# A change to a kernel

A Trainium2 kernel in raw Bass. Each change is traced through the code before it is run; then its result is given, and at the end why.

## The inputs

From the reference program:

~~~python
D_MODEL = 2048
BATCH = 1
SEQ = 256
DEPTH = 1
DEC_BATCH = 8
DEC_SEQ = 4
PAST_LEN = 256
PAGE_SIZE = 128
D_MIX = D_MODEL
CONV_CH = D_MIX // 2
CONV_W = 31
N_HEADS = 8
HEAD_DIM = (D_MIX - CONV_CH) // N_HEADS
ATT_W = N_HEADS * HEAD_DIM
ROT_DIM = HEAD_DIM // 4
ROPE_THETA = 500000.0
WINDOWS = (128, 512, 2048)
DILATIONS = (1, 4, 16)
Q_BLOCK = 128
WIN_MAX = max(WINDOWS)
ATT_SCALE = HEAD_DIM ** -0.5
IN_COLS = 2 * CONV_CH + 3 * ATT_W
N_ADA = 6
PEER_HEADS = 8
PEER_NKEYS = 128
PEER_DK = 128
PEER_TOPK = 16
N_EXPERTS = PEER_NKEYS * PEER_NKEYS
TOK_BLOCK = 128
EPS = 1e-6
kernel_name = 'hymba_conformer_dilated_peer_decode_step'
_drawn_inputs = setup_inputs
def setup_inputs(seed: int = 0) -> dict:
    key = jax.random.key(seed)
    ks = jax.random.split(key, 24)
    def nrm(k, shape, scale):
        return jax.random.normal(k, shape, jnp.float32) * scale
    lw = min(WIN_MAX, PAST_LEN)
    return {
        'x_prompt': nrm(ks[0], (BATCH, SEQ, D_MODEL), 1.0),
        'x_sample': nrm(ks[1], (DEC_BATCH, DEC_SEQ, D_MODEL), 1.0),
        'cache_k': nrm(ks[2], (DEPTH, DEC_BATCH, lw, N_HEADS, HEAD_DIM), 1.0),
        'cache_v': nrm(ks[3], (DEPTH, DEC_BATCH, lw, N_HEADS, HEAD_DIM), 1.0),
        'state_conv': nrm(ks[4], (DEPTH, DEC_BATCH, CONV_W - 1, CONV_CH), 0.5),
        'c_prompt': nrm(ks[5], (BATCH, D_MODEL), 1.0),
        'c_sample': nrm(ks[6], (DEC_BATCH, D_MODEL), 1.0),
        'w_ada': nrm(ks[7], (DEPTH, D_MODEL, N_ADA * D_MODEL), 0.1 * D_MODEL ** -0.5),
        'b_ada': nrm(ks[8], (DEPTH, N_ADA * D_MODEL), 0.01),
        'norm1_g': 1.0 + nrm(ks[9], (DEPTH, D_MODEL), 0.02),
        'w_in': nrm(ks[10], (DEPTH, D_MODEL, IN_COLS), D_MODEL ** -0.5),
        'conv_w': nrm(ks[11], (DEPTH, CONV_W, CONV_CH), CONV_W ** -0.5),
        'conv_b': nrm(ks[12], (DEPTH, CONV_CH), 0.01),
        'conv_ln_g': 1.0 + nrm(ks[13], (DEPTH, CONV_CH), 0.02),
        'conv_ln_b': nrm(ks[14], (DEPTH, CONV_CH), 0.01),
        'attn_out_g': 1.0 + nrm(ks[15], (DEPTH, N_HEADS, HEAD_DIM), 0.02),
        'w_out': nrm(ks[16], (DEPTH, D_MIX, D_MODEL), D_MIX ** -0.5),
        'norm2_g': 1.0 + nrm(ks[17], (DEPTH, D_MODEL), 0.02),
        'peer_wq': nrm(ks[18], (DEPTH, D_MODEL, PEER_HEADS * 2 * PEER_DK), D_MODEL ** -0.5),
        'peer_keys': nrm(ks[19], (DEPTH, PEER_HEADS, 2, PEER_NKEYS, PEER_DK), PEER_DK ** -0.5),
        'peer_u': nrm(ks[20], (DEPTH, N_EXPERTS, D_MODEL), D_MODEL ** -0.5),
        'peer_v': nrm(ks[21], (DEPTH, N_EXPERTS, D_MODEL), PEER_HEADS ** -0.5),
        'final_g': 1.0 + nrm(ks[22], (D_MODEL,), 0.02),
    }
def setup_inputs(seed=0):
    import zlib
    import numpy as np
    out = dict(_drawn_inputs(seed))
    spreads = {}
    factors = {'conv_b': 3.907,
     'conv_ln_g': 25.892,
     'conv_ln_b': 52.957,
     'final_g': 22.194,
     'attn_out_g': 18.397,
     'norm2_g': 14.639}
    for name, (base, spread) in spreads.items():
        noise = np.random.default_rng([zlib.crc32(name.encode()), seed]).standard_normal(out[name].shape)
        drawn = base * np.exp(spread * noise) if base else spread * noise
        out[name] = jnp.asarray(drawn.astype(out[name].dtype))
    for name, factor in factors.items():
        out[name] = (out[name] * factor).astype(out[name].dtype)
    return out
~~~

## The kernel

This version passes the check below. Parts that the changes do not touch are left out, as marked.

~~~python
from contextlib import ExitStack
import concourse.bass as bass
from concourse import mybir
F32 = mybir.dt.float32
F32R = mybir.dt.float32r
BF16 = mybir.dt.bfloat16
U32 = mybir.dt.uint32
ALU = mybir.AluOpType
ACT = mybir.ActivationFunctionType
AX_X = mybir.AxisListType.X
P = 128
D = 2048
KC = D // P
# ... lines 14 to 30 left out
SCALE = float(E) ** -0.5
EPS = 1e-6
N_ADA = 6
TOPK = 16
NK = 128
TB = 16
ND = 192
NGT = T - ND
TBLKS = ND // TB
GI = 8
NG = NK // GI
PP = GI // 2
AHEAD = 2 * GI
AHEAD_TOPK = 12
TOPK_ROWS = (0, 16, 32)
PAIRS = 16 + 7 * 8 + 8
NEG = -3.0e38
UNIT = 1024
TOK_TILES = ((0, 128), (128, 128), (256, 32))
TOPK_HEADS = (8, 8, 2)
ADA_TILES = N_ADA * D // 512
ADA_FIRST = 8
ADA_MID = 8
ADA_MIXER = 4
ADA_BEFORE = ADA_FIRST + ADA_MID
LATE_AT_QUAD = (1, 1, 1, 2, 1, 2, 2, 0)
LATE_SLOTS = 12
LATE_ENDS = (0, 2, 3, 4, 5)
LATE_TAKEN = (3, 4, 6, 7)
MID_QUAD = 2
Q_GLU = 0
Q_QKV = Q_GLU + CT
Q_OUT = Q_QKV + 12
Q_WQ = Q_OUT + KC // 2
Q_PEER = Q_WQ + KC // 2
CW = 32
KV_PAIRS = 3 * H // 2
G_GROUPS = ND // 8
AHEAD_BESIDE_G = KC * (AHEAD - AHEAD_TOPK)
# ... lines 70 to 76 stand in the diff
def spreads_at(n):
    return [t for t in range(NGT) if spread_unit(t) == n]
def tokens_at(n):
    return [t for t in range(NGT) if token_unit(t) == n]
def batches_at(n, delay):
    return [i for i in range(NGT // 8) if spread_unit(8 * i + 7) + delay == n]
# ... lines 83 to 93 stand in the diff
CACHE_SLOT = list(range(16)) + [0, 1, 2, 3, 4, 5, 6, 7, 12, 13, 14, 15, 10, 11, 2, 3]
V_G1, V_G2, V_GF = 0, 16, 32
V_LNG, V_LNB, V_CB, V_AG = 48, 56, 64, 72
V_CW = 80
V_ADA = V_CW + CT * CONV_W
V_N = V_ADA + N_ADA * KC
K_ID, K_ONE, K_IOTA, K_SEL, K_IO16 = 0, 128, 256, 384, 394
K_EPS = 410
K_HEAD = 411
K_N = K_HEAD + 2 * H - 1
M_P, M_S, M_RC, M_RS, M_PERM = 0, 384, 672, 960, 1248
M_N = M_PERM + P
def layer_kernel(nc, xT_d, cT_d, glu0_d, w_ada_d, w_in_d, w_out_d, w_q_d, keys_d, u_d, v_d, u_rows, v_rows, ck_d, cv_d,
                 vecs_d, consts_d, masks_d, y_d, k_out, v_out, conv_out):
    spill_d = nc.dram_tensor("x1_spill", [P, KC * T], F32).ap()
    gates_d = nc.dram_tensor("gates", [TBLKS, P, NK * TB], F32).ap()
    base = [16512]
    def at(name, shape, dt, offset):
        return nc.alloc_sbuf_tensor_at(name, shape, dt, offset=offset)
    def sb(name, shape, dt=F32):
        n = 4
        for s in shape[1:]:
            n *= s
        t = at(name, shape, dt, base[0])
        base[0] += (n + 63) // 64 * 64
        return t
    raw_two = [sb(f"raw_two{b}", [P, 2 * UNIT]) for b in range(4)]
    raw = [raw_two[s // 2][:, UNIT * (s % 2):UNIT * (s % 2 + 1)] for s in range(8)]
    lo = [at(f"lo{s}", [P, UNIT], F32R, 16512 + 4 * UNIT * s) for s in range(8)]
    hi = [sb(f"hi{s}", [P, UNIT], F32R) for s in range(4)]
    act_hi_at = base[0]
    act_hl = sb("act_hl", [P, KC, 2, T], F32R)
    act_hi, act_lo = act_hl[:, :, 0, :], act_hl[:, :, 1, :]
    x_at = base[0]
    xT = sb("xT", [P, KC, T])
    mods_at = base[0]
    mods = sb("mods", [P, N_ADA * KC, NC])
    vecs = sb("vecs", [P, V_N])
    consts = sb("consts", [P, K_N])
# ... lines 133 to 210 left out
    ug = [at(f"ug{b}", [P, D], F32, peer + 51584 + 8192 * b) for b in range(2)]
# ... lines 212 to 240 left out
    with ExitStack() as ctx:
        def sem(name):
            return ctx.enter_context(nc.semaphore(name))
        zb = ctx.enter_context(nc.psum_tensor("zb", [P, 4, 512], F32))
        vb = ctx.enter_context(nc.psum_tensor("vb", [P, 4, 512], F32))
# ... lines 246 to 343 left out
        g2_out = [sem(f"g2_out{b}") for b in range(2)]
        gates_in = [sem(f"gates_in{b}") for b in range(2)]
        first_kept = sem("first_kept")
        z_sum = sem("z_sum")
        gelu_done = sem("gelu_done")
        w_mid = sem("w_mid")
        w_hi_done = sem("w_hi_done")
        w_ready = sem("w_ready")
        vb_free = sem("vb_free")
        hs_turned = sem("hs_turned")
        hs_copied = sem("hs_copied")
        hs_split = sem("hs_split")
        twice_ready = sem("twice_ready")
        spread = sem("spread")
        ys_kept = sem("ys_kept")
        idx_ready = sem("idx_ready")
        ug_in = [sem(f"ug_in{b}") for b in range(2)]
        vg_in = [sem(f"vg_in{b}") for b in range(2)]
        dots_done = sem("dots_done")
        hid_gelu = sem("hid_gelu")
        w_s_ready = sem("w_s_ready")
        w_col_ready = sem("w_col_ready")
        token_used = sem("token_used")
        ys_copied = sem("ys_copied")
        ys_turned = sem("ys_turned")
        x1_in = sem("x1_in")
        x2_ready = sem("x2_ready")
        fin_scaled = sem("fin_scaled")
        sq_added = sem("sq_added")
        y_ready = sem("y_ready")
        y_out = sem("y_out")
        dve_step = sem("dve_step")
        block = ctx.enter_context(nc.Block())
        def late_here(k):
            return tile_here[k] if k < 8 else late_in[k - 8]
        def late_loads(k):
            return len(range(k, 8 * (ADA_TILES - ADA_BEFORE), LATE_SLOTS))
        def ahead_slot(u):
            if u >= 2 * AHEAD - 4:
# ... lines 383 to 391 stand in the diff
            odd = q % 2 if odd is None else odd
            if not isinstance(q, int) or 4 * q + 2 * two > 2:
                sp.wait_ge(unit_used, 4 * q + 2 * two - 2)
            if isinstance(q, int) and q == Q_OUT + 1:
                sp.wait_ge(cache_used, (18, 32)[two])
            if isinstance(q, int) and Q_PEER <= q < Q_PEER + 2:
                sp.wait_ge(ahead_used, (0, 24)[q - Q_PEER] + 2 * two + 2)
            sp.dma_start(raw_two[2 * odd + two][:, :], src).then_inc(raw_in[2 * odd + two], 16)
        def split_hi(act, q, s):
            act.wait_ge(raw_in[2 * (q % 2) + s // 2], 16 * (q // 2) + 16)
            act.wait_ge(unit_used, 4 * q + s + 1)
            if q == Q_OUT:
                act.wait_ge(cache_used, 21 + s)
            if q == Q_PEER:
                act.wait_ge(ahead_used, 2 * AHEAD - 12 + s + 1)
            act.activation(hi[s][:, :], raw[4 * (q % 2) + s], ACT.Copy).then_inc(hi_ready, 1)
        def split_lo(dve, q, s):
            dve.wait_ge(hi_ready, 4 * q + s + 1)
            dve.tensor_tensor(lo[4 * (q % 2) + s][:, :], raw[4 * (q % 2) + s], hi[s][:, :].bitcast(F32), ALU.subtract) \
                .then_inc(lo_ready, 1)
        def open_unit(pe, q0, half, s, tile):
            if half == 0:
                pe.wait_ge(z_free, tile + s + 1)
            pe.wait_ge(lo_ready, 4 * (q0 + half) + s + 5)
            for j in range(8):
                k = 8 * half + j
                w_h, w_l = hi[s][:, j * P:(j + 1) * P], lo[4 * half + s][:, j * P:(j + 1) * P]
                pe.matmul(zb[:, s, 0:T], w_h, act_hi[:, k, :], start=(k == 0), stop=False)
                pe.matmul(zb[:, s, 0:T], w_h, act_lo[:, k, :], start=False, stop=False)
                last = pe.matmul(zb[:, s, 0:T], w_l, act_hi[:, k, :], start=False, stop=(k == KC - 1))
            last.then_inc(unit_used, 1)
        def open_quarter(pe, q0, s, quarter, tile):
            if quarter == 0:
                pe.wait_ge(z_free, tile + s + 1)
                pe.wait_ge(lo_ready, 4 * q0 + s + 5)
            for j in range(4 * quarter, 4 * quarter + 4):
                w_h, w_l = hi[s][:, j * P:(j + 1) * P], lo[s][:, j * P:(j + 1) * P]
                pe.matmul(zb[:, s, 0:T], w_h, act_hi[:, j, :], start=(j == 0), stop=False)
# ... lines 430 to 447 left out
        def project(pe, q, parity, tile, after=None):
# ... lines 449 to 463 left out
        def _(sp):
# ... lines 465 to 489 left out
            def load_late(h):
                for i in range(4 * h, 4 * h + 4):
# ... lines 492 to 494 left out
                    elif k < 2:
                        sp.wait_ge(h_half, 4)
                    elif k < 6:
                        sp.wait_ge(cache_used, 28)
                    elif k < 11:
# ... lines 500 to 524 left out
            for u in range(2 * AHEAD):
# ... lines 526 to 528 left out
                elif u < 12:
# ... lines 530 to 546 left out
            for pp in range(2, PP):
                load_u(Q_PEER + 8 + pp, GI * 2 + 2 * pp)
            with sp.Fori(2, NG - 1) as g:
# ... lines 550 to 552 left out
                for pp in range(1, PP):
                    load_u(q + 4 + pp, GI * g + GI + 2 * pp, pp % 2)
            load_v(Q_PEER + NK - 12, NG - 1)
        @block.gpsimd
        def _(pool):
# ... lines 558 to 608 left out
            pool.dma_start(v_out, qkvT[:, 2 * H:3 * H, :]).then_inc(v_out_done, 16)
            pool.wait_ge(s_score, 1)
            spread_q(1)
            for n in range(20, 32):
                load_cache(n)
            pool.wait_ge(h_split, 2)
            pool.dma_start(keysT[:, :, :], keys_d).then_inc(keys_in, 16)
            pool.wait_ge(h_split, 3)
            pool.dma_start(spill_d, xT[:, :, :].rearrange("p k t -> p (k t)")).then_inc(spilled, 16)
            for i in range(6):
                if i == 4:
                    pool.wait_ge(hs_turned, 1)
                tokens = hF[:, :, ND + NT * i:ND + NT * i + NT]
                pool.tensor_copy(twice[i][:, :, :, :], tokens.unsqueeze(2).to_broadcast([P, KC, 2, NT])) \
                    .then_inc(twice_ready, 1)
            def gather(dst, rows_d, t, done):
                pool.indirect_dma_start(out=dst[:, :], out_offset=None, in_=rows_d,
                                        in_offset=bass.IndirectOffsetOnAxis(ap=idx[:, t:t + 1], axis=0)) \
                    .then_inc(done, 16)
            def load_gates(g):
                src = gates_d[:, :, GI * TB * g:GI * TB * (g + 1)].rearrange("b p x -> p b x")
                pool.dma_start(Gb[g % 2][:, :, :], src).then_inc(gates_in[g % 2], 16)
            def keep_block(blk):
                pool.wait_ge(g_copied, 2 * blk + 4)
                b = (blk + 1) % 2
                pool.dma_start(gates_d[blk], stage[b][:, :, :].rearrange("p i t -> p (i t)")).then_inc(g2_out[b], 16)
            pool.wait_ge(picks_copied, 3 * 3)
            for g in range(G_GROUPS):
                pool.wait_ge(g_ready, g + 1)
                for t in range(8 - ON_POOL, 8):
                    c = 8 * g + t
                    last = pool.tensor_scalar(one1[g % 2][:, t, :], iota, i1T[:, c:c + 1], gT[:, c:c + 1],
                                              ALU.is_equal, ALU.mult)
                last.then_inc(one_pool_ready, 1)
                if g % 2 and g > 2:
                    keep_block(g // 2 - 1)
            keep_block(TBLKS - 1)
            for b in range(2):
# ... lines 647 to 666 stand in the diff
                        gather(vg[t], v_rows, t, vg_in[t])
                    for t in spreads_at(n):
                        if t + 2 < NGT:
                            pool.wait_ge(dots_done, t + 1)
                            gather(ug[t % 2], u_rows, t + 2, ug_in[t % 2])
                    for t in tokens_at(n):
                        if t + 2 < NGT:
                            pool.wait_ge(token_used, t + 1)
                            gather(vg[t % 2], v_rows, t + 2, vg_in[t % 2])
            pool.wait_ge(token_used, NGT)
            pool.dma_start(x2[:, :, :].rearrange("p k t -> p (k t)"), spill_d).then_inc(x1_in, 16)
            pool.wait_ge(v_out_done, 16)
            pool.wait_ge(k_out_done, 16)
            pool.wait_ge(y_out, 16 * 4)
        @block.scalar
        def _(act):
            def quad_hi(q):
                for s in range(4):
                    split_hi(act, q, s)
            def two_hi(q, s):
                for i in range(s, s + 2):
                    split_hi(act, q, i)
            def next_hi(q0, j):
                if j < 2:
                    if j == 0 and q0 != Q_GLU:
                        quad_hi(q0 + 1)
                    two_hi(q0 + 2, 2 * j)
                else:
                    quad_hi(q0 + 1 + j)
            eps = consts[:, K_EPS:K_EPS + 1]
            def root(total, n, ready, k):
                act.wait_ge(ready, k)
                act.activation(rs[:, :], total, ACT.Sqrt, bias=eps, scale=1.0 / n).then_inc(root_ready, 1)
            for dst, src, arrived in ((cT[:, :, :], cT_d, c_in), (xT[:, :, :], xT_d, x_in),
                                      (consts[:, :], consts_d, consts_in), (vecs[:, :], vecs_d, vecs_in)):
                act.dma_start(dst, src).then_inc(arrived, 16)
            act.sem_inc(z_free, 4)
            act.sem_inc(row_copied, 2)
# ... lines 705 to 967 left out
            def round_w(e, pp, par):
                out = w_first[par] if pp == 0 else w_rest[pp - 1]
# ... lines 970 to 993 left out
            def gelu(p):
                b = p % 2
                act.wait_ge(z_sum, 2 * p + 2)
                act.activation(gl[b][:, :, :], zs[b][:, :, :], ACT.Gelu).then_inc(gelu_done, 1)
            def weigh_hi(g, pp, par):
                b, out = pp % 2, w_first[par] if pp == 0 else w_rest[pp - 1]
                act.wait_ge(z_sum, 2 * (PP * (g - 2) + pp) + 2)
                act.activation(gl[b][:, :, :], zs[b][:, :, :], ACT.Gelu).then_inc(gelu_done, 1)
                act.wait_ge(w_mid, PP * g + pp + 1)
                act.activation(out[:, :, 0, :], w_f[:, :, :], ACT.Copy).then_inc(w_hi_done, 1)
            def keep_sums():
                act.activation(ys[:, :], vb[:, 2, :], ACT.Copy).then_inc(ys_copied, 1)
            def beside(n):
                for i in batches_at(n, 3):
                    act.wait_ge(dots_done, 8 * i + 8)
                    act.activation(hid_s[:, 8 * i:8 * i + 8], hid_s[:, 8 * i:8 * i + 8], ACT.Gelu).then_inc(hid_gelu, 1)
                for i, t in enumerate(BATCH_ENDS):
                    if n == token_unit(t) + 1:
                        act.wait_ge(token_used, t + 1)
                        keep_sums()
                    if i < 2 and n == token_unit(t) + 3:
                        act.wait_ge(ys_turned, i + 1)
                        act.activation(y_kept[i][:, :, :].rearrange("p k t -> p (k t)"), vb[:, 2, :], ACT.Copy) \
                            .then_inc(ys_kept, 1)
            def quad_beside(q, n):
                for s in range(4):
                    beside(n + s)
                    split_hi(act, q, s)
            def u_quad(q, g, pp, par):
                quad_hi(q + 1)
                weigh_hi(g, pp, par)
            def body(g, par):
                q, n = Q_PEER + 8 * g - 4, 32 * (g - 2)
                quad_beside(q + 1, n)
                weigh_hi(g + 1, 0, 1 - par)
                for c in range(4):
                    quad_beside(q + 2 + c, n + 4 + 4 * c)
                for pp in range(1, PP):
                    quad_beside(q + 5 + pp, n + 16 + 4 * pp)
                    weigh_hi(g + 1, pp, 1 - par)
            round_w(1, 1, 0)
            for e in range(2, PP + 1):
                split_hi(act, Q_PEER + 1, e - 2)
                round_w(e, e % PP, e // PP)
            split_hi(act, Q_PEER + 1, 3)
            quad_hi(Q_PEER + 2)
            quad_hi(Q_PEER + 3)
            gelu(0)
            quad_hi(Q_PEER + 4)
            quad_hi(Q_PEER + 5)
            for pp in range(1, PP):
                round_w(PP + pp, pp, 1)
                split_hi(act, Q_PEER + 6, pp - 1)
            split_hi(act, Q_PEER + 6, 3)
            quad_hi(Q_PEER + 7)
            gelu(1)
            two_hi(Q_PEER + 8, 0)
            split_hi(act, Q_PEER + 8, 2)
            round_w(2 * PP, 0, 0)
            split_hi(act, Q_PEER + 8, 3)
# ... lines 1054 to 1061 stand in the diff
                quad_hi(Q_PEER + NK - 11 + c)
            def scaled(k):
                for c in range(4 * k, 4 * k + 4):
                    last = act.activation(fin[:, c, :], x2[:, c, :], ACT.Copy, scale=vecs[:, V_GF + c:V_GF + c + 1])
                last.then_inc(fin_scaled, 1)
            for k in range(4):
                act.wait_ge(x2_ready, k + 1)
                act.activation(sq[:, 4 * k:4 * k + 4, :], x2[:, 4 * k:4 * k + 4, :], ACT.Square).then_inc(sq_ready, 1)
                if k < 3:
                    scaled(k)
                if k == 0:
                    quad_hi(Q_PEER + NK - 9)
            root(vb[:, 0, 0:T], D, stat_ready, 3)
            scaled(3)
            for k in range(4):
                act.wait_ge(y_ready, k + 1)
                act.dma_start(y_d[:, 4 * k:4 * k + 4], fin[:, 4 * k:4 * k + 4, :]).then_inc(y_out, 16)
        @block.tensor
        def _(pe):
            pe.sem_inc(unit_used, 4)
            pe.sem_inc(row_turned, 2)
            pe.sem_inc(g_ready, 2)
            def channel_sum(out, src, chunks, done):
                for k in range(chunks):
                    last = pe.matmul(out, ones, src[:, k, :], start=(k == 0), stop=(k == chunks - 1))
                last.then_inc(done, 1)
            pe.wait_ge(silu_done, 1)
            sel = consts[:, K_SEL:K_SEL + NC]
            def ada_quad(slots, n, b, part):
                out = vb[:, 1 + b, :]
                if part == 0:
                    pe.wait_ge(row_copied, n + 1)
                for s in range(4):
                    u = 4 * part + s
                    pe.wait_ge(tile_here[u], 16 * n + 16)
                    tile = slots[u]
                    for j in range(2):
                        k = 2 * u + j
                        rows = out[CW * (k % 4):CW * (k % 4) + CW, :]
# ... lines 1101 to 1320 left out
            for j in range(KC // 2):
# ... lines 1322 to 1326 left out
                elif j == 1:
# ... lines 1328 to 1403 left out
                        rows = slice(n * g, n * g + n)
                        last = pe.matmul(zb[m * g:m * g + m, 2, c * P:c * P + n], picks[rows, c, 0:m],
                                         ident[rows, rows], start=True, stop=True)
                last.then_inc(picks_turned, 1)
            def ahead(c):
                i, k, u = c // KC, c % KC, c // 8
                if k == 0 and i >= 2:
                    pe.wait_ge(ahead_gelu, i - 1)
                if c % 8 == 0:
                    if u < 4:
                        pe.wait_ge(first_in[u], 32)
                    else:
                        pe.wait_ge(tile_here[u % 8], 16 * (ADA_BEFORE + late_loads(u % 8) + (u - 4) // 8) + 16)
                done = pe.matmul(zb[:, i % 2, 0:ND], ahead_in[ahead_slot(u)][:, P * (c % 8):P * (c % 8) + P],
                                 hF[:, k, 0:ND], start=(k == 0), stop=(k == KC - 1))
                if c % 8 == 7:
                    done.then_inc(ahead_used, 1)
            for c in range(AHEAD_TOPK // 2 * KC):
                ahead(c)
            turn_picks(0)
            for c in range(AHEAD_TOPK // 2 * KC, (AHEAD_TOPK - 2) * KC):
                ahead(c)
            turn_picks(1)
            for c in range((AHEAD_TOPK - 2) * KC, AHEAD_TOPK * KC - KC // 2):
                ahead(c)
            turn_picks(2)
            for c in range(AHEAD_TOPK * KC - KC // 2, AHEAD_TOPK * KC):
                ahead(c)
            pe.wait_ge(picks_copied, 3 * 3)
            for g in range(G_GROUPS):
                b = g % 2
                pe.wait_ge(g_copied, g + 1)
                pe.wait_ge(one_ready, g + 1)
                pe.wait_ge(one_pool_ready, g + 1)
                for t in range(8):
                    last = pe.matmul(vb[:, 2 * b + t // 4, NK * (t % 4):NK * (t % 4) + NK], one1[b][:, t, :],
                                     one2[b][:, t, :], start=True, stop=True)
                last.then_inc(g_ready, 1)
# ... lines 1442 to 1449 stand in the diff
                        pe.wait_ge(z_sum, 4 + m - 3 + 1)
                    elif 2 <= r < 2 + KC:
                        pe.wait_ge(vb_free, 2 + KC * (i + 2) + r - 2 + 1)
                    else:
                        pe.wait_ge(z_sum, 8 + 8 * i + (r if r < 2 else r - KC) + 1)
            def u_quad(q, p, pp, n=None, ahead_banks=False):
                for s in range(4):
                    if s % 2 == 0:
# ... lines 1458 to 1464 stand in the diff
                        k = 8 * (s % 2) + j
                        w_h, w_l = hi[s][:, j * P:(j + 1) * P], lo[4 * (q % 2) + s][:, j * P:(j + 1) * P]
                        if k == KC - 1:
                            pe.matmul(out[:, 0:ND], w_l, act_hl[:, k, 0, 0:ND], start=False, stop=False)
                        last = pe.matmul(out[:, 0:2 * ND], w_h, act_hl[:, k, :, 0:ND], start=(k == 0), stop=(k == KC - 1))
                        if k < KC - 1:
                            last = pe.matmul(out[:, 0:ND], w_l, act_hl[:, k, 0, 0:ND], start=False, stop=False)
                    last.then_inc(unit_used, 1)
                    if n is not None:
                        beside(n + s)
            def v_blocks(q, c, par, out, e0, e1):
                s = c % 4
                for e in range(e0, e1):
                    v_h, v_l = hi[s][:, P * e:P * e + P], lo[4 * (q % 2) + s][:, P * e:P * e + P]
                    w = w_first[par] if e < 2 else w_rest[e // 2 - 1]
                    if e == GI - 1:
                        pe.matmul(out[:, 0:ND], v_l, w[:, e % 2, 0, :], start=False, stop=False)
                    last = pe.matmul(out[:, 0:2 * ND], v_h, w[:, e % 2, :, :], start=(e == 0), stop=(e == GI - 1))
                    if e < GI - 1:
# ... lines 1484 to 1498 stand in the diff
                rows = h_rows[i // 2][:, i % 2, :] if i < 4 else h_tail[i - 4][:, :]
                for j in range(4):
                    strip = slice(TS * j, TS * j + TS)
                    last = pe.matmul(zb[:, j, :], pick_tail[strip, j, tt:tt + 1].to_broadcast([TS, P]), rows[strip, :],
                                     start=True, stop=True)
                last.then_inc(spread, 1)
            def value_token(t):
                b = t % 2
                if t and t % TS == 0:
                    pe.wait_ge(ys_kept, t // TS)
                pe.wait_ge(w_col_ready, t + 1)
                pe.wait_ge(vg_in[b], 8 * (t - b) + 16)
                for j in range(4):
                    last = pe.matmul(vb[TS * j:TS * j + TS, 2, :], w_col[b][:, :], vg[b][:, 512 * j:512 * j + 512],
                                     start=(t % TS == 0), stop=(t in BATCH_ENDS))
                last.then_inc(token_used, 1)
            def turn_sums(i):
                pe.wait_ge(ys_copied, i + 1)
                for kk in range(4):
                    last = pe.transpose(vb[:, 2, P * kk:P * kk + P], ys[:, P * kk:P * kk + P], ident)
                last.then_inc(ys_turned, 1)
            def beside(n):
                for t in spreads_at(n):
                    spread_token(t)
                for t in tokens_at(n):
                    value_token(t)
                for i, t in enumerate(BATCH_ENDS):
                    if n == token_unit(t) + 2:
                        turn_sums(i)
            def body(g, par):
                q, p, n = Q_PEER + 8 * g - 4, PP * (g - 1), 32 * (g - 2)
                u_quad(q, p, 0, n)
                pe.wait_ge(w_ready, PP * g + PP)
                for c in range(KC):
                    v_unit(q + 1 + c // 4, g, c, par)
                    beside(n + 4 + c)
                for pp in range(1, PP):
                    u_quad(q + 4 + pp, p + pp, pp, n + 16 + 4 * pp)
            u_quad(Q_PEER, 0, 0, ahead_banks=True)
            pe.wait_ge(g_copied, G_GROUPS + 2)
# ... lines 1539 to 1545 stand in the diff
                beside(c - 24)
            u_quad(Q_PEER + 10, 2, 2, -8)
            u_quad(Q_PEER + 11, 3, 3, -4)
            for g in range(2, NG - 1):
                body(g, g % 2)
            q = Q_PEER + NK - 12
            pe.wait_ge(w_ready, PP * NG - 1)
            for c in range(4):
                pe.wait_ge(dots_done, NGT)
                pe.wait_ge(lo_ready, 4 * q + c + 5)
                v_blocks(q, c, 1, zb[:, c, :], 0, GI - 2)
            pe.wait_ge(w_ready, PP * NG)
            for c in range(4):
                v_blocks(q, c, 1, zb[:, c, :], GI - 2, GI).then_inc(unit_used, 1)
            for c in range(4, KC):
                pe.wait_ge(vb_free, KC * (NG - 1) + c - 1)
                pe.wait_ge(lo_ready, 4 * (q + c // 4) + c % 4 + 5)
                v_blocks(q + c // 4, c, 1, zb[:, c % 4, :], 0, GI).then_inc(unit_used, 1)
            for k in range(2):
                pe.wait_ge(sq_added, KC // 2 + k)
                pe.matmul(vb[:, 0, 0:T], ones, sq[:, 4 * k, :], start=(k == 0), stop=False)
            for k in range(8, KC):
                if k % 4 == 0:
                    pe.wait_ge(sq_ready, KC // 2 + 2 + k // 4)
                last = pe.matmul(vb[:, 0, 0:T], ones, sq[:, k, :], start=False, stop=(k == KC - 1))
            last.then_inc(stat_ready, 1)
        @block.vector
        def _(dve):
            steps = [0]
            def mark(ins):
                steps[0] += 1
                return ins.then_inc(dve_step, 1)
            def settle():
                dve.wait_ge(dve_step, steps[0])
            def quad_lo(q):
                for s in range(4):
                    split_lo(dve, q, s)
            def two_lo(q, s):
                for i in range(s, s + 2):
# ... lines 1585 to 1605 left out
            def normed_lo(c, done, hi_done):
# ... lines 1607 to 1611 left out
                elif c < 2 or done == 0:
# ... lines 1613 to 1619 left out
            dve.sem_inc(vb_free, 2)
# ... lines 1621 to 1997 left out
            def add_halves(q, p, e):
                dve.wait_ge(unit_used, 4 * q + 2 * e + 6)
                halves = z_bank(p, e)[:, 0:2 * ND].rearrange("p (h t) -> p t h", h=2)
                dve.tensor_reduce(zs[p % 2][:, e, :], halves, AX_X, ALU.add).then_inc(z_sum, 1)
            def weigh(e, pp, par, gates_wait):
                if isinstance(e, int) and e < 2 * PP:
                    values, gates = gl_ahead[:, 2 * e:2 * e + 2, :], G_first[:, par, :, :]
                    dve.wait_ge(ahead_gelu, 2 * e + 2)
                    if e:
                        dve.wait_ge(w_ready, e)
                else:
                    values, gates = gl[pp % 2][:, :, :], Gb[par]
                    dve.wait_ge(gelu_done, e - 2 * PP + 1)
                if pp == 0 and gates_wait is None:
                    dve.wait_ge(first_kept, 1)
                elif pp == 0:
                    dve.wait_ge(gates_in[par], gates_wait)
                gates = gates[:, :, 2 * TB * pp:2 * TB * pp + 2 * TB].rearrange("p b (e t) -> p e b t", e=2)
                dve.tensor_tensor(w_f[:, :, :].rearrange("p e (b t) -> p e b t", t=TB),
                                  values.rearrange("p e (b t) -> p e b t", t=TB), gates, ALU.mult).then_inc(w_mid, 1)
            def weigh_lo(e, pp, par):
                out = w_first[par] if pp == 0 else w_rest[pp - 1]
                dve.wait_ge(w_hi_done, e + 1)
                dve.tensor_tensor(out[:, :, 1, :], w_f[:, :, :], out[:, :, 0, :].bitcast(F32), ALU.subtract) \
                    .then_inc(w_ready, 1)
            def dot(t):
                b = t % 2
                dve.wait_ge(ug_in[b], 8 * (t - b) + 16)
                dve.wait_ge(spread, t + 1)
                dve.tensor_tensor_reduce(ug[b][:, :], ug[b][:, :], zb[:, :, :].rearrange("p j x -> p (j x)"), 1.0, 0.0,
# ... lines 2028 to 2049 left out
            def beside(n):
                for t in spreads_at(n):
                    dot(t)
                for i in batches_at(n, 6):
                    dve.wait_ge(hid_gelu, i + 1)
                    dve.tensor_tensor(w_s[:, 8 * i:8 * i + 8], hid_s[:, 8 * i:8 * i + 8],
                                      gT[:, ND + 8 * i:ND + 8 * i + 8], ALU.mult).then_inc(w_s_ready, 1)
                for t in tokens_at(n + 2):
                    column(t)
                if n == token_unit(NGT - 1) + 10:
                    residual_gathered()
                if LAST_QUADS <= n < LAST_QUADS + 8:
                    k = 2 * (n - LAST_QUADS)
                    mark(dve.tensor_tensor(acc[:, k:k + 2, 0, :], acc[:, k:k + 2, 0, :], acc[:, k:k + 2, 1, :], ALU.add))
                if n >= LAST_QUADS + 8:
                    settle()
                    for k in range(4 * (n - LAST_QUADS - 8), 4 * (n - LAST_QUADS - 7)):
                        mark(dve.scalar_tensor_tensor(x2[:, k, 0:ND], acc[:, k, 0, :], m_g5[:, k, 0:1], x2[:, k, 0:ND],
                                                      ALU.mult, ALU.add))
            def u_quad(q, g, pp, par, gates_wait, n=None):
                for s in range(4):
                    if s >= 2:
                        add_halves(q, PP * (g - 2) + pp, s - 2)
                    if n is not None:
                        beside(n + s)
                    split_lo(dve, q + 1, s)
                weigh(PP * g + pp, pp, par, gates_wait)
                weigh_lo(PP * g + pp, pp, par)
            def add_sums(q, g, c):
                dve.wait_ge(unit_used, 4 * q + c % 4 + 5)
                sums = v_bank(g, c)[:, 0:2 * ND].rearrange("p (h t) -> p h t", h=2)
                if g == 0:
                    dve.tensor_copy(acc[:, c, :, :], sums).then_inc(vb_free, 1)
                else:
                    dve.tensor_tensor(acc[:, c, :, :], acc[:, c, :, :], sums, ALU.add).then_inc(vb_free, 1)
            def body(g, par):
                q, n = Q_PEER + 8 * g - 4, 32 * (g - 2)
                gates_wait = 8 * (g + 1 - (1 - par))
                u_quad(q, g + 1, 0, 1 - par, gates_wait, n)
                for c in range(KC):
                    add_sums(q + 1 + c // 4, g, c)
                    beside(n + 4 + c)
                    split_lo(dve, q + 2 + c // 4, c % 4)
                for pp in range(1, PP):
                    u_quad(q + 4 + pp, g + 1, pp, 1 - par, gates_wait, n + 16 + 4 * pp)
            two_lo(Q_PEER, 0)
            dve.wait_ge(g2_out[1], 16 * (TBLKS // 2))
            weigh(0, 0, 0, None)
            split_lo(dve, Q_PEER, 2)
            weigh_lo(0, 0, 0)
            weigh(1, 1, 0, None)
            split_lo(dve, Q_PEER, 3)
            weigh_lo(1, 1, 0)
            weigh(2, 2, 0, None)
            weigh_lo(2, 2, 0)
            for e in range(PP - 1, PP + 1):
                weigh(e, e % PP, e // PP, None)
                split_lo(dve, Q_PEER + 1, e - PP + 1)
                weigh_lo(e, e % PP, e // PP)
            two_lo(Q_PEER + 1, 2)
            for c in range(KC):
                add_sums(Q_PEER + 1 + c // 4, 0, c)
                split_lo(dve, Q_PEER + 2 + c // 4, c % 4)
# ... lines 2113 to 2124 stand in the diff
                split_lo(dve, Q_PEER + 7 + c // 4, c % 4)
                if c == 1:
                    add_halves(Q_PEER + 5, 1, 0)
                    add_halves(Q_PEER + 5, 1, 1)
                beside(c - 24)
                if c == 5:
                    weigh(2 * PP, 0, 0, 16)
                if c == 6:
                    weigh_lo(2 * PP, 0, 0)
            weigh(2 * PP + 1, 1, 0, 16)
            weigh_lo(2 * PP + 1, 1, 0)
            for pp in range(2, PP):
                u_quad(Q_PEER + 8 + pp, 2, pp, 0, 16, 4 * pp - 16)
            for g in range(2, NG - 1):
                body(g, g % 2)
            settle()
            for c in range(KC):
                q = Q_PEER + NK - 12 + c // 4
                if c < KC - 4:
                    split_lo(dve, q + 1, c % 4)
                dve.wait_ge(unit_used, 4 * q + c % 4 + 5)
                for h in range(2):
                    last = dve.scalar_tensor_tensor(x2[:, c, 0:ND], zb[:, c % 4, ND * h:ND * h + ND], m_g5[:, c, 0:1],
                                                    x2[:, c, 0:ND], ALU.mult, ALU.add)
                    if h == 0:
                        mark(last)
                        settle()
                last.then_inc(vb_free, 1)
                if c % 4 == 3:
                    dve.wait_ge(vb_free, KC * (NG - 1) + c + 3)
                    dve.sem_inc(x2_ready, 1)
                if c in (9, 13):
                    k = c - 9
                    dve.wait_ge(sq_ready, KC // 2 + 2 + k // 4)
                    mark(dve.tensor_tensor(sq[:, k:k + 2, :], sq[:, k:k + 2, :], sq[:, k + 2:k + 4, :], ALU.add))
                    settle()
                    dve.tensor_tensor(sq[:, k, :], sq[:, k, :], sq[:, k + 1, :], ALU.add).then_inc(sq_added, 1)
            inverse_rms(5)
            for k in range(4):
                dve.wait_ge(fin_scaled, k + 1)
                rows = fin[:, 4 * k:4 * k + 4, :]
                dve.tensor_tensor(rows, rows, over(rs[:, :], 4), ALU.mult).then_inc(y_ready, 1)
_OUTS = [("y", (P, KC, T)), ("k", (P, H, T)), ("v", (P, H, T)), ("conv", (P, CT, GW - SEQ))]
def kernel(**a):
    import numpy as np
# ... lines 2170 to 2189 left out
    v_units = a["peer_v"][0].reshape(P, NG, GI, KC // 2, 2, P).transpose(1, 3, 0, 4, 2, 5).reshape(NG, KC // 2, P, 2 * UNIT)
# ... lines 2191 to 2225 left out
    ins = {
# ... lines 2227 to 2230 left out
        "u": u, "v": v_units, "u_rows": a["peer_u"][0], "v_rows": a["peer_v"][0], "ck": ck, "cv": cv,
# ... lines 2232 to 2248 left out
~~~

## The check

Each version is built for the chip and then run in the instruction-level simulator with its race detector on. The run must end, and the outputs must be finite and agree with the reference within bounds. A version can fail by a data race, a semaphore race, a deadlock, NaN or inf, wrong values, a read of memory that it has not written, or a refusal by the build. The simulator fills memory that was never written with NaN and refuses most reads of bytes that still belong to an earlier tile. The race detector takes semaphore waits and drains, with what follows from them, as order. Queue order serves between TensorE's matmuls and transposes, except in the row-tile case below; on another engine it does not order a compute instruction's write after an earlier compute instruction's read, whatever the distance. It also counts as data races, when nothing orders them, two engines on one PSUM bank and 32-partition quadrant, reads included; two matmuls from different row tiles of one tiling mode into one bank and quadrant; and two Pool instructions in which different Q7 cores both read or both write the same 16 partitions, the cores being counted from each operand's start partition. A wait on an engine's compute instruction covers its earlier compute instructions. Most reads of SBUF or PSUM bytes last written under another tensor's name are refused, padding included.

## Change 1, to the kernel above

~~~diff
--- before.py
+++ after.py
@@ -70,7 +70,7 @@
 NT = 16
 BATCH_ENDS = (TS - 1, 2 * TS - 1, NGT - 1)
 def spread_unit(t):
-    return 4 * t - 20
+    return 25 * t // 6 - 36
 def token_unit(t):
     return spread_unit(t + 10)
 LAST_QUADS = 32 * (NG - 3) - 12
@@ -83,11 +83,13 @@
 ON_POOL = 2
 SUM_BANKS = (3, 0, 1)
 def z_slot(p, e):
+    if p == 1:
+        return e - 2 - KC
     if p < PP:
         return 2 * (p - 2) + e
     return 4 + 24 * (p // PP - 1) + (e if p % PP == 0 else 16 + 2 * (p % PP) + e)
 def v_slot(g, c):
-    return 4 + 24 * (g - 2) + 2 + c
+    return c - KC if g == 1 else 4 + 24 * (g - 2) + 2 + c
 ZB = TS + DS
 PROMPT_COLS = ((0, 128), (128, 384))
 V_TURNS = ((0, 0), (1, 0), (2, 0), (0, 1), (1, 1), (2, 1))
@@ -383,9 +385,9 @@
                 return 12 + u % 4
             return u if u < 4 else (8 if (u - 4) % 8 < 4 else 4) + u % 4
         def z_bank(p, e):
-            return zb[:, 2 * p + e, :] if p < 2 else vb[:, SUM_BANKS[z_slot(p, e) % 3], :]
+            return zb[:, e, :] if p == 0 else vb[:, SUM_BANKS[z_slot(p, e) % 3], :]
         def v_bank(g, c):
-            return vb[:, c % 2, :] if g < 2 else vb[:, SUM_BANKS[v_slot(g, c) % 3], :]
+            return vb[:, c % 2, :] if g == 0 else vb[:, SUM_BANKS[v_slot(g, c) % 3], :]
         def over(ap, n):
             return ap.unsqueeze(1).to_broadcast([ap.shape[0], n, ap.shape[1]])
         def load(sp, q, two, src, odd=None):
@@ -647,20 +649,20 @@
                 pool.wait_ge(g2_out[b], 16 * ((TBLKS + 1 - b) // 2))
             pool.wait_ge(ahead_used, 2 * AHEAD)
             pool.wait_ge(idx_ready, 1)
+            for t in range(2):
+                gather(ug[t], u_rows, t, ug_in[t])
             pool.wait_ge(w_ready, PP)
-            pool.wait_ge(vb_free, 2 + 8)
+            pool.wait_ge(vb_free, 2 + 4)
             load_gates(2)
-            for t in range(2):
-                pool.wait_ge(vb_free, 2 + 11 + 4 * t)
-                gather(ug[t], u_rows, t, ug_in[t])
-            pool.wait_ge(w_ready, 2 * PP)
-            pool.wait_ge(vb_free, 2 + KC + 4)
-            load_gates(3)
-            for g in range(1, NG - 1):
+            for g in range(0, NG - 1):
                 if 2 <= g < NG - 2:
                     pool.wait_ge(w_ready, PP * g + PP)
                     load_gates(g + 2)
                 for n in range(32 * (g - 2), 32 * (g - 1)):
+                    if n == -20:
+                        pool.wait_ge(w_ready, 2 * PP)
+                        pool.wait_ge(vb_free, 2 + KC + 4)
+                        load_gates(3)
                     if n in (-16, -12):
                         t = (n + 16) // 4
                         pool.wait_ge(vb_free, 2 + KC + 8 + 4 * t)
@@ -1054,8 +1056,9 @@
             quad_hi(Q_PEER + 9)
             quad_hi(Q_PEER + 10)
             round_w(2 * PP + 1, 1, 0)
-            u_quad(Q_PEER + 10, 2, 2, 0)
-            u_quad(Q_PEER + 11, 2, 3, 0)
+            for pp in range(2, PP):
+                quad_beside(Q_PEER + 9 + pp, 4 * pp - 16)
+                weigh_hi(2, pp, 0)
             for g in range(2, NG - 1):
                 body(g, g % 2)
             for c in range(2):
@@ -1442,8 +1445,12 @@
                 for c in range(AHEAD_BESIDE_G * g // G_GROUPS, AHEAD_BESIDE_G * (g + 1) // G_GROUPS):
                     ahead(AHEAD_TOPK * KC + c)
             def wait_bank(m):
-                if m in (1, 2):
-                    pe.wait_ge(vb_free, 2 + 2 * KC - 2 + m)
+                if -KC - 2 < m <= -KC:
+                    pe.wait_ge(vb_free, 2 + 2 * KC + m)
+                elif -KC < m <= -KC + 2:
+                    pe.wait_ge(z_sum, 2 + m + KC)
+                elif -KC + 2 < m <= 2:
+                    pe.wait_ge(vb_free, 2 + 2 * KC + m - 2)
                 elif m >= 3:
                     i, r = divmod(m - 3 - 4, 24)
                     if m - 3 < 4:
@@ -1458,7 +1465,7 @@
                         out = z_bank(p, s // 2)
                         if ahead_banks:
                             pe.wait_ge(ahead_gelu, AHEAD - 1 + s // 2)
-                        elif p >= 2:
+                        else:
                             wait_bank(z_slot(p, s // 2))
                     pe.wait_ge(lo_ready, 4 * q + s + 5)
                     for j in range(8):
@@ -1484,15 +1491,15 @@
                         last = pe.matmul(out[:, 0:ND], v_l, w[:, e % 2, 0, :], start=False, stop=False)
                 return last
             def v_unit(q, g, c, par):
-                if g < 2:
-                    pe.wait_ge(vb_free, KC * g + c + 1)
+                if g == 0:
+                    pe.wait_ge(vb_free, c + 1)
                 else:
                     wait_bank(v_slot(g, c))
                 pe.wait_ge(lo_ready, 4 * q + c % 4 + 5)
                 v_blocks(q, c, par, v_bank(g, c), 0, GI).then_inc(unit_used, 1)
             def spread_token(t):
                 if t == 0:
-                    pe.wait_ge(z_sum, 4)
+                    pe.wait_ge(z_sum, 2)
                 else:
                     pe.wait_ge(dots_done, t)
                 i, tt = t // NT, t % NT
@@ -1539,7 +1546,8 @@
             pe.wait_ge(w_ready, PP)
             for c in range(KC):
                 v_unit(Q_PEER + 1 + c // 4, 0, c, 0)
-            u_quad(Q_PEER + 5, 1, 1)
+                beside(c - 44)
+            u_quad(Q_PEER + 5, 1, 1, -28)
             pe.wait_ge(w_ready, 2 * PP)
             for c in range(KC):
                 v_unit(Q_PEER + 6 + c // 4, 1, c, 1)
@@ -2113,12 +2121,15 @@
                 if c == 4:
                     add_halves(Q_PEER, 0, 0)
                     add_halves(Q_PEER, 0, 1)
+                beside(c - 44)
             weigh(PP + 1, 1, 1, None)
             weigh_lo(PP + 1, 1, 1)
             for pp in range(2, PP):
                 weigh(PP + pp, pp, 1, None)
                 split_lo(dve, Q_PEER + 6, pp - 2)
                 weigh_lo(PP + pp, pp, 1)
+            for i in range(4):
+                beside(i - 28)
             two_lo(Q_PEER + 6, 2)
             for c in range(KC):
                 add_sums(Q_PEER + 6 + c // 4, 1, c)
~~~

### Trace

1. The hunks, in order.
- `spread_unit` becomes `25 * t // 6 - 36`, which moves the spreads and dots, and with them columns and tokens.
- `z_slot(1, e)` and `v_slot(1, c)` become negative slots.
- `z_bank` and `v_bank` put p=1 and g=1 into the three-bank rotation (3, 0, 1) of `vb`.
- Pool: the first `ug` gathers move ahead of `w_ready`, `load_gates(2)` waits `vb_free` 2+4, the loop starts at g=0, and `load_gates(3)` sits at n == -20.
- ACT: two `u_quad` calls become `quad_beside` plus `weigh_hi`.
- PE: `wait_bank` gets branches for negative slots, `u_quad` waits for every p that is not an ahead bank, `v_unit` uses `wait_bank` for g=1, the first `spread_token` waits `z_sum` 2, and `beside(c - 44)` and n=-28 are added.
- DVE: `beside(c - 44)` and four `beside(i - 28)` are added.

2. Schedule numbers. NGT=96 and KC=16. `spread_unit` gives -36, -32, -28, -24, -20, -16, -11 for t=0..6 and 395-36=359 for t=95. `token_unit(0)`=41-36=5 and `token_unit(95)`=437-36=401. PE covers -44..-29, -28..-25, -24..-9, -8..-5, -4..-1, then 0..415 in the bodies; DVE covers the same numbers. ACT starts at -8, and its first batch falls at spread_unit(7)+3 = -7+3 = -4, which is covered. `residual_gathered` lands at 411, below the x2 updates that start at 412. No unit is skipped.

3. Does a column precede its weights? The batch product comes at spread_unit(8i+7)+6 and the column at spread_unit(8i+10)-2. For i=0 these are -1 and 3; three tokens are worth 12 or 13 units, which exceeds 8. The order holds.

4. Bank rotation. Slots -18 and -17 belong to p=1, -16..-1 to v of g=1, 0..3 to p=2 and 3. Slot -18 is bank 3, -17 bank 0, -16 bank 1, -15 bank 3. Bank 3 was last used by the G matmuls, and `pe.wait_ge(g_copied, G_GROUPS + 2)` closes those before this unit. For -17 the wait is `vb_free` 2+32-17=17, which is c=14 of g=0 in bank 0; for -16 it is 18, c=15 in bank 1. For -15 it is `z_sum` 3 and for -14 `z_sum` 4, the two sums of p=1. For -13 it is 19, c=0 of g=1; for 2 it is 34, c=15 of g=1. Slot 3 waits `z_sum` 5, the first sum of p=2. Every count names the right previous reader, so the banks themselves are safe if the waits can be met.

5. First spread. t=0 is at n=-36, so c=8 of the first v loop. Its `z_sum` 2 comes from `add_halves(Q_PEER, 0, ...)` at DVE's c=4. p=1 no longer writes `zb`, so banks 2 and 3 need no sum of p=1. DVE's dot at c=8 then needs spread 1, which PE issues after `v_unit` c=8; that unit wants `vb_free` 9 from c=6. This closes without a cycle. t=1 at c=12 is alike.

6. Pool's early part. The gathers for t=0 and 1 now follow `ahead_used` 32, `idx_ready` and both `g2_out` waits. `keep_block` has also waited for `g_copied` 26, so the G stage is over. What else shares bytes at `peer + 51584` is in left-out lines; no guess is made. At n=-36 Pool waits `dots_done` 1 and gathers t=2, so `ug_in[0]` reaches 32, which `dot(2)` needs (8*2+16=32).

7. Is n=-28 safe? PE spreads t=2 after the first unit of `u_quad(Q_PEER + 5, 1, 1, -28)`, with `dots_done` 2 met at DVE's c=12. DVE's `split_lo(Q_PEER + 6, pp - 2)` needs ACT's halves, which need only units 0 and 1 of that quad. PE does not need `dot(2)` before n=-24. No cycle arises.

8. Does PE get through v of g=1? After `w_ready` 8, `v_unit(Q_PEER + 6, 1, 0, 1)` has m=-16 and waits `vb_free` 18, already met. PE then spreads t=3 at n=-24, needing `dots_done` 3, which DVE's `beside(-28)` supplies. Next is c=1: `v_slot(1, 1)` = 1-16 = -15, so `pe.wait_ge(z_sum, 2 + m + KC)` asks for 3.

9. Who raises `z_sum` to 3? The printed incrementer is `add_halves`, two per p. The calls before this point are the two of p=0, leaving 2. The next calls are in DVE's g=1 loop:
   `add_sums(Q_PEER + 6 + c // 4, 1, c)`, then `split_lo`, then `if c == 1: add_halves(Q_PEER + 5, 1, 0)`.
   At c=0 DVE waits `unit_used` 4*(Q_PEER+6)+5, satisfied by the first unit, then splits and does `dot(3)`. At c=1 it first runs `add_sums`, which waits `unit_used` 4*(Q_PEER+6)+6. `unit_used` begins at 4 and counts one per unit, so that value is exactly the finish of `v_unit` c=1.

10. Can something else break this circle? PE holds `v_unit` c=1 until `z_sum` 3. DVE holds `add_halves` for p=1 until `v_unit` c=1 has finished. Both engines run their own instruction streams in order, as the Trainium skill's overview describes, with synchronisation only through semaphores. ACT's `gelu(1)` waits for `z_sum` 4 and raises no sum. An initial value on `z_sum` is ruled out by the consistent counts: `gelu(0)` takes 2 and the removed line took 4 after two pairs. In the old code c=1 went to `vb[:, 1, :]` with a wait on `vb_free` and none on `z_sum`, so the sum of p=1 at c==1 was late but harmless.

11. Remaining places. Pool at n=-20 waits `vb_free` 22, which DVE could reach only after c=3 of this loop, so Pool stalls as well. Later `wait_bank` values are consistent. ACT's replaced calls split quads +11 and +12 and run `weigh_hi(2, 2, 0)` and `weigh_hi(2, 3, 0)` as before.

12. Weighing. The earlier `ug` gather is only a possible race, resting on unseen layout. The circle between PE at slot -15 and DVE at c=1 is present on every schedule and stops PE, DVE, and then ACT, Pool and SP. The forecast is a deadlock at the second v unit of group 1.

Verdict before the run: it deadlocks (chance of passing: 3 in 100).

### Result

The version deadlocked.

~~~text
DeadlockException: Deadlock detected!
simulate(): machine quiescent with 16 timeline(s) still parked — deadlock:
  core 0 I-10966: parked on SemWait { wait: SyncWait { sync_type: semaphore, id: 222, ant_name: Some("z_sum"), wait_mode: sem_ge_imm, wait_value: Some(3), wait_reg: None }, receive_overhead_ns: 12 }
  core 0 I-1372: parked on SemWait { wait: SyncWait { sync_type: semaphore, id: 227, ant_name: Some("vb_free"), wait_mode: sem_ge_imm, wait_value: Some(22), wait_reg: None }, receive_overhead_ns: 8 }
  core 0 I-22253: parked on SemWait { wait: SyncWait { sync_type: semaphore, id: 127, ant_name: Some("unit_used"), wait_mode: sem_ge_imm, wait_value: Some(174), wait_reg: None }, receive_overhead_ns: 7 }
  core 0 I-3210: parked on SemWait { wait: SyncWait { sync_type: semaphore, id: 127, ant_name: Some("unit_used"), wait_mode: sem_ge_imm, wait_value: Some(174), wait_reg: None }, receive_overhead_ns: 8 }
[cut]
~~~

## Trying a fix

Steps 8 to 10 found this circle. `z_sum` 3 is PE's wait at slot -15; `unit_used` 174 = 4*42+6 is `add_sums` at c=1, with `Q_PEER` 36; `vb_free` 22 is Pool's. The sums of p=1 must precede that wait, so they move to c=0.

~~~diff
--- before.py
+++ after.py
@@ -2135,5 +2135,5 @@
                 add_sums(Q_PEER + 6 + c // 4, 1, c)
                 split_lo(dve, Q_PEER + 7 + c // 4, c % 4)
-                if c == 1:
+                if c == 0:
                     add_halves(Q_PEER + 5, 1, 0)
                     add_halves(Q_PEER + 5, 1, 1)
~~~

At c=0 DVE needs only the first v unit, already let through by `vb_free` 18, and ACT's first half of `Q_PEER + 7`, which needs that same unit. The sums then raise `z_sum` to 4, freeing slots -15 and -14, while PE's c=0 result sits in another bank. Counts and their order stay unchanged. The main risk is a race the deadlock hid, likely only at the early `ug` gathers, whose byte sharing rests on left-out lines. Chance of passing: 82 in 100.

The patched version passed the check.

The run confirms the cure in the simulator; a chip was not tried. Counts and each bank's readers stay as before. In the patched version `v_unit` c=1 waits until VectorE has read c=0 and split `Q_PEER + 7`, s=0, an order that its bank does not need. The place before the loop, after the `Q_PEER + 6` splits, would spare that, since the sums need only quad `Q_PEER + 5`.

## Why change 1 failed

The rule comes from the code's waits: a unit may wait for its bank's last reader only if nothing that must come before that reader waits, directly or through another engine, for the unit or for later work of the unit's engine. Before the change p=1 stood in banks 2 and 3 of `zb` and group 1's blocks in `vb` with waits on `vb_free` and none on `z_sum`, so the late sums held up no `v_unit` up to c=3. The first spread, after c=4, waited for `z_sum` 4, and VectorE needed only the units up to c=1 to reach those sums. A chip would hang too (not run): the Trainium skill's architecture page gives each engine its own instruction stream, joined only by semaphores.

The trace in hindsight. The forecast was right. Step 9 decided it, with step 8 giving PE's wait: the pair for p=1 comes after the `add_sums` of c=1. Step 11's stall of Pool also appears in the message.

Step 6 left the earlier `ug` gathers open because the layout is in left-out lines, and step 12 called them a possible race; the patched version keeps those gathers and the check reports nothing there. The use of `dots_done` in steps 6, 7 and 8 rests on an increment in left-out lines, and step 10's zero start of `z_sum` was inferred from counts; the wait parked on 3 agrees with it.

To carry over. When a PSUM bank rotation is extended to earlier units, find for each new wait the instruction that raises its semaphore, and check that nothing before it on its own engine waits, directly or through another engine, for the unit being held back or for work queued behind that unit.
